# A change to a kernel

A Trainium2 kernel in raw Bass. Each change is traced through the code before it is run; then its result is given, and at the end why.

## The inputs

From the reference program:

~~~python
D_MODEL = 1024
BATCH = 1
SEQ = 256
DEPTH = 2
HEAD_DIM = 64
CHUNK = 64
FOX_HEADS = 4
FOX_BLOCK = 128
GLA_HEADS = 4
GLA_LOWRANK = 16
GLA_TAU = 16.0
RET_HEADS = 4
ROPE_THETA = 10000.0
SSD_HEADS = 8
SSD_GROUPS = 2
SSD_STATE = 64
SSD_CONV = 4
SSD_INNER = SSD_HEADS * HEAD_DIM
SSD_CONV_CH = SSD_INNER + 2 * SSD_GROUPS * SSD_STATE
FOX_W = FOX_HEADS * HEAD_DIM
GLA_W = GLA_HEADS * HEAD_DIM
RET_W = RET_HEADS * HEAD_DIM
N_BRANCH = 4
FFN_HIDDEN = ((8 * D_MODEL + 3 * 256 - 1) // (3 * 256)) * 256
NORM_EPS = 1e-6
IN_SPLITS = (FOX_W, FOX_W, FOX_W, FOX_HEADS,
             GLA_W, GLA_W, GLA_W, GLA_LOWRANK, GLA_W,
             RET_W, RET_W, RET_W, RET_W,
             SSD_INNER, SSD_CONV_CH, SSD_HEADS,
             N_BRANCH * D_MODEL)
N_IN = sum(IN_SPLITS)
N_BRANCHES = 4
BRANCH_WIDTH = D_MODEL // N_BRANCHES
MOBA_HEADS = 4
MOBA_HEAD_DIM = BRANCH_WIDTH // MOBA_HEADS
MOBA_BLOCK = 256
MOBA_TOPK = 3
Q_BLOCK = 128
CONV_WIDTH = 3
DIFF_HEADS = 4
def setup_inputs(seed=0):
    out = dict(first_inputs(seed))
    for name, value in second_inputs(seed + 1).items():
        if name != "x":
            out[name + "_2"] = value
    return out
def setup_inputs(seed=0):
    import zlib
    import numpy as np
    out = dict(_drawn_inputs(seed))
    spreads = {}
    factors = {'fox_qn': 3.825,
     'fox_kn': 5.695,
     'gla_norm': 2.858,
     'ret_norm': 2.851,
     'ssd_conv_b': 3.059,
     'diff_lambda_2': 2.89,
     'ssd_norm': 2.985,
     'diff_subln_g_2': 3.668,
     'pool_scale_2': 2.999,
     'ffn_norm_g_2': 2.861}
    for name, (base, spread) in spreads.items():
        noise = np.random.default_rng([zlib.crc32(name.encode()), seed]).standard_normal(out[name].shape)
        drawn = base * np.exp(spread * noise) if base else spread * noise
        out[name] = jnp.asarray(drawn.astype(out[name].dtype))
    for name, factor in factors.items():
        out[name] = (out[name] * factor).astype(out[name].dtype)
    return out
~~~

## The kernel

This version passes the check below. Parts that the changes do not touch are left out, as marked.

~~~python
import math
from contextlib import ExitStack
import numpy as np
import concourse.bass as bass
from concourse import mybir
F32 = mybir.dt.float32
F32R = mybir.dt.float32r
I32 = mybir.dt.int32
U32 = mybir.dt.uint32
ALU = mybir.AluOpType
ACT = mybir.ActivationFunctionType
AX = mybir.AxisListType.X
P = 128
D = 1024
S = 256
KT = D // P
NT = S // P
# ... lines 18 to 25 left out
FB = 256
RAW = 6
HI = 3
# ... lines 29 to 55 left out
    at = 0
# ... lines 57 to 61 left out
    return np.eye(P, dtype=np.float32)
# ... lines 63 to 78 left out
def parameter_block(v):
# ... lines 80 to 85 left out
    one = lambda n: np.ones((P, L1, n), np.float32)
    none = lambda n: np.zeros((P, L1, n), np.float32)
    taps = lambda m: np.concatenate([cols(m[:, w]) for w in range(m.shape[1])], 2)
    half = lambda m: np.concatenate([twice(m), none(1)], 2)
# ... lines 90 to 99 left out
    at, out = 0, []
# ... lines 101 to 123 left out
def block_chunks(wa, wb, wd):
    J = wa.shape[1] // FB
    both = np.concatenate([wa.reshape(D, J, FB), wb.reshape(D, J, FB)], 2).reshape(D, J * 2 * FB)
# ... lines 127 to 177 left out
def program(nc, a, out, stop=99):
    ctx = ExitStack()
    with ctx:
# ... lines 181 to 185 left out
        top = [base + (-base) % 64]
        def sb(name, shape, dtype=F32, at=None):
            size = int(np.prod(shape[1:])) * 4
            if at is None:
                at = top[0]
                top[0] += size + (-size) % 32
                assert top[0] <= base + room, (name, top[0] - base, room)
            return nc.alloc_sbuf_tensor_at(name, shape, dtype, offset=at)
        ring_at = top[0]
# ... lines 195 to 202 stand in the diff
        g_at = top[0]
        gates = sb("gates", [P, NT, 4096])
        ghi = sb("ghi", [P, 2, NT, P], F32R, at=u_at)
        glo = sb("glo", [P, 2, NT, P], F32R, at=u_at + 2048)
        ghi2 = sb("ghi2", [P, 2, NT, P], F32R, at=u_at + 16384)
# ... lines 208 to 213 stand in the diff
        y = sb("y", [P, D], at=u_at + 11264)
        mhi = sb("mhi", [P, KT, S], F32R, at=u_at + 4096)
        mlo = sb("mlo", [P, KT, S], F32R, at=u_at + 16384 + 4096)
        hrow = sb("hrow", [P, NT, D], at=g_at)
        rope_t = sb("rope_t", [P, 3, NT, 8, 32], at=g_at + 8192)
        sq = sb("sq", [P, NT, 512], at=g_at + 16384)
        fgain = sb("fgain", [P, D], at=g_at + 16384)
        NC = max(v[0] + v[1] for v in CST.values())
        cst = sb("cst", [P, NC])
        def C(name, lo_=0, n=None):
            at, w = CST[name]
            return cst[:, at + lo_:at + (w if n is None else lo_ + n)]
        ident_t = sb("ident_t", [P, P])
# ... lines 227 to 236 left out
        nstat = sb("nstat", [P, 8])
        type1_at = top[0]
        nar_at = top[0]
        wsm = sb("wsm", [P, L1, KT, 28])
        wsm_lo = sb("wsm_lo", [P, L1, KT, 28], F32R, at=nar_at)
# ... lines 242 to 247 left out
        E = sb("E", [P, 6, 256])
# ... lines 249 to 269 left out
        top[0] = type1_at
# ... lines 271 to 284 left out
        top[0] = max(type1_end, type2_end)
        ybT = sb("ybT", [P, 2, S], at=u_at + 4 * 2560)
        plT = sb("plT", [P, 2, S], at=u_at + 4 * 2560 + 2048)
        yrows = [[sb(f"y{i}_{part}", [P, 2, S], F32R, at=at_ + 2048 * (part == "lo")) for part in ("hi", "lo")]
                 for i, at_ in ((1, u_at + 28672), (2, u_at + 12288), (3, kq2_at + 4096))]
# ... lines 290 to 328 left out
        if top[0] > base + room:
            raise ValueError("SBUF")
        bank = [ctx.enter_context(nc.psum_tensor(f"bank{i}", [P, 512], F32)) for i in range(8)]
        X = [4, 5, 6, 7]
# ... lines 333 to 336 left out
        def sem(name):
            return ctx.enter_context(nc.semaphore(name))
        full = [sem(f"bank_full{i}") for i in range(8)]
        free = [sem(f"bank_free{i}") for i in range(8)]
        raw_full = [sem(f"raw_full{i}") for i in range(RAW)]
        hi_ready = sem("hi_ready")
        lo_ready = sem("lo_ready")
        w_used = sem("w_used")
        half_done = sem("half_done")
        up_done = sem("branch_half_done")
        x_loaded, cst_loaded, par_loaded = sem("x_loaded"), sem("cst_loaded"), sem("par_loaded")
        narrow_rounded, narrow_split, glab_loaded = sem("narrow_rounded"), sem("narrow_split"), sem("glab_loaded")
        ident_loaded, bias_loaded = sem("ident_loaded"), sem("bias_loaded")
        par2_loaded, rows_out, bias_in, fgain_in, stored = (sem(n) for n in
            ("par2_loaded", "bias_rows_out", "bias_in", "final_gain_in", "stored"))
        narrow_loaded, tiles_set = sem("narrow_loaded"), sem("constant_tiles_set")
        tri_ready = sem("triangles_ready")
        strips_zeroed = sem("strips_zeroed")
        angles_ready, rot_ready, rates_ready = sem("angles_ready"), sem("rotary_ready"), sem("rates_ready")
        lam_summed, lam_exp = sem("lambda_sums"), sem("lambda_exp")
        first_in = [sem(f"first_weights_in{i}") for i in range(3)]
# ... lines 358 to 363 stand in the diff
        rows_gained = sem("rows_gained")
        pick_ready = sem("pick_ready")
        gather_hi = sem("gather_hi")
        normal_out, slots_zeroed, places_ready, slots_filled = (sem(n) for n in
            ("normal_rows_out", "slots_zeroed", "places_ready", "slots_filled"))
        pulsed = sem("pool_pulsed")
        rows_normal, root_ready = sem("rows_normal"), sem("final_root_ready")
        slot_in, xg_in, y_out, rows_back, x_summed = (sem(n) for n in
            ("slot_in", "gathered_rows_in", "expert_rows_out", "expert_rows_back", "x_summed"))
        moe_gain_in = sem("moe_gain_in")
        dve_link, act_link, pool_link = sem("vector_link"), sem("scalar_link"), sem("pool_link")
# ... lines 375 to 380 left out
        T = {name: sem(name) for name in STEPS}
        def at(name, l, n=1):
            return l * STEPS[name] + n
        uses, fulls = [0] * 8, [0] * 8
        USE, FULL, CH, FFB, HALF = {}, {}, {}, {}, {}
        UPS = {}
        def gbank(n, t, k=None):
            return 2 * ((n + (k is not None and k[0] == "mix2")) % 2) + t
# ... lines 389 to 396 left out
        def branch_of(j):
            n, kt = divmod(j, 10)
# ... lines 399 to 401 left out
        def claim(key, *banks, streamed=False):
            for b in banks:
                uses[b] += 1
                USE[key, b] = uses[b]
                if not streamed:
                    fulls[b] += 1
                    FULL[key, b] = fulls[b]
        phases = []
# ... lines 410 to 414 left out
        phases = phases[:2 * stop]
# ... lines 416 to 418 left out
        for k in phases:
# ... lines 420 to 425 left out
            if k[0] in ("mix1", "mix2"):
# ... lines 427 to 439 left out
                if k[0] == "mix1":
                    for i in range(1, ny):
                        claim((k, "yT", i), X[i % 4])
                    for n in range(2):
                        for br in range(4):
                            claim((k, "up", n, br), *up_banks(k, n, br), streamed=True)
# ... lines 446 to 448 left out
                for i in range(4):
                    claim((k, "mT", i), mbank(k, i))
                claim((k, "out"), 0, 1, 2, 3, streamed=True)
# ... lines 452 to 454 left out
            else:
                J = FFJ[k[0]]
                FFB[k] = ffb
                if k[0] == "moe":
                    claim((k, "logits"), X[0])
                    claim((k, "router"), X[0])
                    claim((k, "rank"), X[1])
                    claim((k, "gather"), 2, 3)
                    u0, f0 = list(uses), list(fulls)
                    for j in range(J):
                        claim((k, "U", j), j % 2, streamed=True)
                        if j == J - 1:
                            claim((k, "next"), 2, 3)
                        claim((k, "T", j), j % 2)
                    claim((k, "D"), X[0], X[1], streamed=True)
                    JU, JF = [m - n for m, n in zip(uses, u0)], [m - n for m, n in zip(fulls, f0)]
                    HALF[k, "last"] = len(HALF) + 1
                    claim((k, "turned"), X[2])
                    for b in (2, 3):
                        uses[b], fulls[b] = uses[b] - 1, fulls[b] - 1
                    claim((k, "scatter"), X[2], X[3], 2, 3)
# ... lines 476 to 484 stand in the diff
                    ffb += 2 * J
                    last_x = [(b, USE[(k, "D"), b] + 1) for b in X]
# ... lines 487 to 492 stand in the diff
            return USE[key, b]
        def ev(key, b):
            return USE[key, b] + 1
        def fl(key, b):
            return FULL[key, b]
        def ybank(k, i):
            return X[i % 4] if k[0] == "mix1" else X[2] if i in (0, 2) else X[3]
        def yrow(k, kt, part):
            if k[0] == "mix2" and kt > 1:
                return yrows[kt // 2 - 1][part][:, kt % 2, :]
            return (xhi, xlo)[part][:, 8 + kt if kt < 2 else kt - 2, :]
        def branch_sem(k, j):
            return (w_used, CH[k] + 32 + j // 4 + 1) if j % 4 == 3 else (up_done, UPS[k, j])
        def strips(a):
            return zs[:, a].rearrange("p t (j s) -> p t s j", s=32)
        def walk(eng, J, u0, tr, u1, dn, middle=None, late=lambda: None):
            u0(0, 0, 0)
            u1(0, 0, 1)
            u0(1, 0, 2)
            tr(0, 0)
            u1(1, 0, 3)
            dn(0, 0, 4)
            n = (J - 3) // 2
            def blocks(first, end):
                with eng.Fori(first, end) as it:
                    for j in (1, 2):
                        u0(j + 1, it, 2 + 3 * j)
                        tr(j, it)
                        u1(j + 1, it, 3 + 3 * j)
                        dn(j, it, 4 + 3 * j)
            if middle is None:
                blocks(0, n)
            else:
                blocks(0, n // 2)
                middle()
                blocks(n // 2, n)
            for j in range(1 + 2 * n, J - 1):
                u0(j + 1, 0, 2 + 3 * j)
                tr(j, 0)
                u1(j + 1, 0, 3 + 3 * j)
                dn(j, 0, 4 + 3 * j)
            late()
            tr(J - 1, 0)
            dn(J - 1, 0, 3 * J - 1)
        def job_walk(eng, J, first, last, u0, tr, u1, dn, behind, late, after=lambda j: None):
# ... lines 538 to 575 left out
        def _(sp):
# ... lines 577 to 582 left out
            def fetch(c, src, e=0, per=0):
                if c >= RAW:
                    sp.wait_ge(w_used, c - RAW + 1 + per * e)
                sp.dma_start(raw[:, c % RAW, :], src).then_inc(raw_full[c % RAW], 16)
# ... lines 587 to 618 left out
        def _(pe):
            mm = nc.tensor.matmul
            ident = ident_t[:, :]
            def tr(dst, src):
                return nc.tensor.transpose(dst, src, ident)
            def gemm_half(banks, c, k0, start, stop, it=0, middle=lambda: None):
                s, h = c % RAW, c % HI
                if c > 0:
                    pe.wait_ge(lo_ready, c + 1 + 6 * it)
                for k in range(4):
                    if c == 0 and k < 3:
                        pe.wait_ge(first_lo, k + 1)
                    elif c == 0:
                        pe.wait_ge(lo_ready, 1)
                    if k == 2:
                        middle()
                    for t in range(NT):
                        tok = slice(t * P, t * P + P)
                        wh, wl = (w[:, i, k * 512:k * 512 + 512] for w, i in ((hi, h), (lo, s)))
                        mm(bank[banks[t]][:, :], xhi[:, k0 + k, tok], wh, start=start and k == 0, stop=False)
                        mm(bank[banks[t]][:, :], xlo[:, k0 + k, tok], wh, start=False, stop=False)
                        last = mm(bank[banks[t]][:, :], xhi[:, k0 + k, tok], wl, start=False, stop=stop and k == 3)
                last.then_inc(w_used, 1)
            def gemm_rows(banks, c, lhs, first, final, it=0, by_half=False, by_columns=False, middle=lambda: None):
                s, h = c % RAW, c % HI
                pe.wait_ge(lo_ready, c + 1 + 6 * it)
                def part(k, t, n):
# ... lines 646 to 680 left out
            def norm(k, tiles):
# ... lines 682 to 689 left out
            def next_norm(k):
                if k in NEXT and NEXT[k][2] != "moe":
                    norm(NEXT[k], (0, 1))
            def rest_of_norm(k):
                key = ("norm", k[1], k[0])
                pe.wait_ge(free[X[1]], ev(key, X[1]))
                if READY[key] is not None:
                    norm(key, (2, 3))
# ... lines 698 to 866 left out
            def strip_scores(k, keys, width, r):
                def part(hs, cols, qs, ks, done):
# ... lines 869 to 951 left out
            def mixer(k):
# ... lines 953 to 958 left out
                def branch_pair(br):
# ... lines 960 to 966 left out
                    for n in range(2):
                        banks = up_banks(k, n, br)
                        for b in banks:
                            pe.wait_ge(free[b], use((k, "up", n, br), b))
# ... lines 971 to 978 left out
                        last.then_inc(up_done if n == 0 else w_used, 1)
                def merged_columns(half):
                    pe.wait_ge(T[name], at(name, l, 2 * half + 2))
                    for i in (2 * half, 2 * half + 1):
                        transposes_to((k, "mT", i), mbank(k, i), [u[:, t, (2 * i + j) * P:(2 * i + j + 1) * P] for j in range(2) for t in range(NT)])
                def branches():
                    c = c0 + 2 * nb
                    for j in range(4 * ny):
                        n, br, kt = branch_of(j)
                        banks, starts, ends = up_banks(k, n, br), j == 0 or branch_end(j - 1), branch_end(j)
                        s, h, o = (c + j // 4) % RAW, (c + j // 4) % HI, j % 4 * 512
                        if j % 4 == 0:
                            pe.wait_ge(lo_ready, c + j // 4 + 1)
                        if starts:
                            for b in banks:
                                pe.wait_ge(free[b], use((k, "up", n, br), b))
                        if n == 0 and kt % 2 == 0:
                            pe.wait_ge(free[ybank(k, kt // 2)], ev((k, "yT", kt // 2), ybank(k, kt // 2)))
# ... lines 997 to 1002 left out
                        if j % 4 == 3:
                            last.then_inc(w_used, 1)
                        elif ends:
                            last.then_inc(up_done, 1)
                        if ends and (n, br) == (1, 2):
                            merged_columns(0)
                pe.wait_ge(free[X[0]], ev(("norm", l, k[0]), X[0]))
                for pos in range(2 * nb):
                    n, half = divmod(pos, 2)
                    banks = [gbank(n, t, k) for t in range(NT)]
                    if half == 0:
                        for b in banks:
                            pe.wait_ge(free[b], use((k, "gemm", n), b))
                    gemm_half(banks, c0 + pos_step(k, pos), 4 * half, half == 0, half == 1,
                              middle=(lambda: rest_of_norm(k)) if pos == 0 else (lambda: merged_columns(0)) if not first and pos == 25 else lambda: None)
                    if pos == 0:
                        for i in (2, 3):
                            pe.wait_ge(free[X[i]], ev(("norm", l, k[0]), X[i]))
                        if k == phases[1]:
                            pe.wait_ge(cst_loaded, 16)
                    if pos == 1 and k == phases[1]:
                        b = X[3]
                        pe.wait_ge(bias_loaded, 16 * 3)
                        pe.wait_ge(free[b], use("bias_rows", b))
                        mm(bank[b][0:8, 0:384], tab[0:33, :], onehot[0:33, :], start=True, stop=True).then_inc(full[b], 1)
# ... lines 1028 to 1043 left out
                for b in range(4) if first else range(2):
                    pe.wait_ge(free[b], use((k, "out"), b))
                def other_columns():
                    for b in (2, 3):
                        pe.wait_ge(free[b], use((k, "out"), b))
                for i in range(4):
                    pe.wait_ge(free[mbank(k, i)], ev((k, "mT", i), mbank(k, i)))
                    gemm_rows((0, 1, 2, 3), c, lambda kk, t: (mhi[:, 2 * i + kk, t * P:t * P + P], mlo[:, 2 * i + kk, t * P:t * P + P]),
                              i == 0, i == 3, by_half=i == 3, by_columns=i == 0 and not first,
                              middle=(lambda: next_norm(k)) if i == 3 else (lambda: merged_columns(1)) if i == 1
                              else other_columns if i == 0 and not first else lambda: None)
                    c += 1
            def feed_forward(k, J):
                c0 = CH[k]
                def up(j, it, c, half):
# ... lines 1059 to 1090 stand in the diff
                for i in range(2):
                    b = 2 + i
                    pe.wait_ge(free[b], use((k, "gather"), b))
                    for m in range(4):
                        for t in range(NT):
                            last = mm(bank[b][:, m * P:m * P + P], hrow[:, t, (4 * i + m) * P:(4 * i + m + 1) * P],
                                      pick[:, t, :], start=t == 0, stop=t == NT - 1)
                    last.then_inc(full[b], 1)
            def scatter(k, J, nj):
                last = nj - 1
                def turned():
                    b = X[2]
                    pe.wait_ge(pick_ready, 2)
                    pe.wait_ge(free[b], use((k, "turned"), b))
                    for t in range(NT):
                        done = tr(bank[b][:, t * P:t * P + P], pick_g[:, t, :])
                    done.then_inc(full[b], 1)
                down_rows(k, J, J - 1, 0, 0, nj, between=turned, by_half=True)
                for b, (t, n) in zip((X[2], X[3], 2, 3), ((0, 0), (0, 1), (1, 0), (1, 1))):
                    pe.wait_ge(free[b], use((k, "scatter"), b) + JU[b] * last)
                    pe.wait_ge(free[X[n]], ev((k, "D"), X[n]) + JU[X[n]] * last)
                    mm(bank[b][:, :], pick_t[:, t, :], y[:, n * 512:n * 512 + 512], start=True, stop=True).then_inc(full[b], 1)
            def down_rows(k, J, j, it, o, e, job=None, between=lambda: None, by_half=False):
# ... lines 1114 to 1116 left out
                s, h = c % RAW, c % HI
                pe.wait_ge(lo_ready, c + 1 + 6 * it + 3 * J * e)
                def part(m, n):
                    dst, first, final = bank[X[n]][:, :], j == 0 and m == 0, j == J - 1 and m == 1
# ... lines 1121 to 1131 left out
                last.then_inc(w_used, 1)
            def expert_job(k, J, e, first, last):
                c0, per = CH[k] - 1, 3 * J
                def up(j, it, c, half):
                    b = j % 2
                    if half == 0:
                        pe.wait_ge(free[b], use((k, "U", j), b) + 2 * it + JU[b] * e)
                    if j == 0:
                        pe.wait_ge(free[2 + half], ev((k, "gather"), 2 + half) + JU[2 + half] * e)
                    s, h = (c0 + c) % RAW, (c0 + c) % HI
                    pe.wait_ge(lo_ready, c0 + c + 1 + 6 * it + per * e)
                    for m in range(4):
                        kt, w = 4 * half + m, slice(m * 512, m * 512 + 512)
                        mm(bank[b][:, :], xhi[:, kt, 0:P], hi[:, h, w], start=kt == 0, stop=False)
                        mm(bank[b][:, :], xlo[:, kt, 0:P], hi[:, h, w], start=False, stop=False)
                        last = mm(bank[b][:, :], xhi[:, kt, 0:P], lo[:, s, w], start=False, stop=kt == KT - 1)
                    last.then_inc(w_used, 1)
                def next_rows():
                    pe.wait_ge(xg_in, 16 * e + 16)
                    for i in range(2):
                        b = 2 + i
                        pe.wait_ge(free[b], use((k, "next"), b) + JU[b] * e)
                        for m in range(4):
                            last = tr(bank[b][:, m * P:m * P + P], xg[:, (4 * i + m) * P:(4 * i + m + 1) * P])
                        last.then_inc(full[b], 1)
                def turn(j, it):
                    b = j % 2
                    if last and j == J - 1:
                        return
                    turn_block(j, it)
                def turn_block(j, it):
                    b = j % 2
                    pe.wait_ge(free[b], use((k, "T", j), b) + 2 * it + JU[b] * e)
                    tr(bank[b][:, 0:P], gprod[:, 0, 0:P])
                    tr(bank[b][:, P:2 * P], gprod[:, 0, P:2 * P]).then_inc(full[b], 1)
                def down(j, it, c):
                    if j == 0:
                        for b in (X[0], X[1]):
                            pe.wait_ge(free[b], use((k, "D"), b) + JU[b] * e)
# ... lines 1171 to 1210 left out
        def _(act):
# ... lines 1212 to 1216 left out
            def go(dst, src, f, **kw):
                return nc.scalar.activation(dst, src, f, **kw)
            def conv(c, it=0, eo=0, per=0):
                if c >= END and not per:
                    return
                act.wait_ge(raw_full[c % RAW], 16 * (c // RAW + 1) + 16 * it + 16 * (per // RAW) * eo)
                if c >= HI:
                    act.wait_ge(w_used, c - HI + 1 + 6 * it + per * eo)
                go(hi[:, c % HI, :], raw[:, c % RAW, :], ACT.Copy).then_inc(hi_ready, 1)
# ... lines 1226 to 1236 left out
            def norm(k, n, ready):
# ... lines 1238 to 1246 left out
                def scale():
# ... lines 1248 to 1265 left out
                for i in range(4):
                    b = X[i]
                    act.wait_ge(full[b], fl(k, b))
                    for j in range(2):
                        kt = 2 * i + j
# ... lines 1271 to 1299 left out
            def gemm_out(k, n):
# ... lines 1301 to 1303 left out
                for t in range(NT):
# ... lines 1305 to 1307 left out
                    else:
                        o = (n - mixb) * 512
                        evac((k, "gemm", n), b, gates[:, t, o:o + 512], bank[b][:, :], ACT.Tanh,
                             scale=nstat[:, 6 + t:7 + t])
            def wait_full(key, b):
                act.wait_ge(full[b], fl(key, b))
# ... lines 1314 to 1418 left out
            def work2(k, pos):
# ... lines 1420 to 1422 left out
                if pos in (2, 10):
                    key = (k, "aqk" if pos == 2 else "dqk")
                    for i, scale in ((0, 1.0), (2, 0.125 if pos == 2 else 32 ** -0.5)):
                        b = X[1 if i == 0 else 0]
                        wait_full(key, b)
                        go(kq2[:, i].rearrange("p a b -> p (a b)"), bank[b][:, :], ACT.Copy, scale=scale).then_inc(T["kq2_hi"], 1)
# ... lines 1429 to 1453 left out
            def round_y(k, i):
# ... lines 1455 to 1461 left out
                for j in range(2):
                    kt = 2 * i + j
# ... lines 1464 to 1466 left out
            def round_merged(k, half):
                for i in (2 * half, 2 * half + 1):
                    b = mbank(k, i)
                    wait_full((k, "mT", i), b)
                    go(mhi[:, 2 * i:2 * i + 2, :], bank[b][:, :].rearrange("p (j t) -> p j t", j=2), ACT.Copy,
                       scale=0.5).then_inc(T["m_hi" if k[0] == "mix1" else "m_hi_b"], 1)
            def mixer(k):
# ... lines 1474 to 1476 left out
                for pos in range(2 * nb):
                    if pos > 0 or k == phases[1]:
                        conv(c0 + pos_step(k, pos) + 2)
# ... lines 1480 to 1482 left out
                    if k == phases[1] and pos == 10:
                        rotation()
                    if k == phases[1] and pos == 17:
# ... lines 1486 to 1490 left out
                    if not first and pos in UP_AT:
                        conv(c0 + up_step(UP_AT[pos]) + 2)
                c = c0 + 2 * nb
                if first:
                    for i in range(1, ny):
                        round_y(k, i)
                    for j in range(4 * ny):
                        if j % 4 == 0:
                            conv(c + j // 4 + 2)
                        if branch_end(j) and branch_of(j)[0:2] == (1, 2):
                            round_merged(k, 0)
                c += ny
                for i in range(4):
                    conv(c + i + 2)
                    if i == 1:
                        round_merged(k, 1)
            def feed_forward(k, J):
# ... lines 1508 to 1521 stand in the diff
                    b = 2 + i
                    act.wait_ge(full[b], fl((k, "gather"), b) + JF[b] * e)
                    go(xhi[:, 4 * i:4 * i + 4, 0:P], bank[b][:, :].rearrange("p (m n) -> p m n", m=4), ACT.Copy).then_inc(gather_hi, 1)
            def rows_done(k, J, o, e, by_half=False, halves=(0, 1)):
                for n in halves:
                    if by_half and n == 0:
                        act.wait_ge(half_done, HALF[k, "last"])
                    else:
                        act.wait_ge(w_used, CH[k] - 1 + o + 1 + 3 * J * e)
                    go(y[:, n * 512:n * 512 + 512], bank[X[n]][:, :], ACT.Copy).then_inc(free[X[n]], 1)
            def expert_job(k, J, e, first, last):
                c0, per = CH[k] - 1, 3 * J
                def down(j, it, c):
                    if not (last and j == J - 2):
                        conv(c0 + c + 2, it, e, per)
                def up_done(j, it, c):
                    conv(c0 + c + 2, it, e, per)
                    if j == 0 and not first:
                        rows_done(k, J, 1, e, halves=(0,))
                    act.wait_ge(w_used, c0 + c + 1 + 6 * it + per * e)
                    go(silu[:, 0, :], bank[j % 2][:, 0:FB], ACT.Silu).then_inc(silu_done, 1)
                def turn(j, it):
                    b = j % 2
                    act.wait_ge(full[b], fl((k, "T", j), b) + it + JF[b] * e)
                    go(ghi[:, :, j % 2, :], bank[b][:, 0:FB].rearrange("p (a b) -> p a b", a=2), ACT.Copy).then_inc(ghi_done, 1)
                    if j == 0 and not first:
                        rows_done(k, J, 1, e, halves=(1,))
                job_walk(act, J, first, last, lambda j, it, c: conv(c0 + c + 2, it, e, per), turn, up_done, down, lambda: None, lambda: gathered(k, e + 1))
# ... lines 1550 to 1558 left out
            act.dma_start(ident_t[:, :], a["ident"]).then_inc(ident_loaded, 16)
# ... lines 1560 to 1563 left out
            for k, ready in zip(phases, XREADY):
# ... lines 1565 to 1571 left out
                else:
                    def normalised(t):
                        act.wait_ge(rows_gained, t + 1)
                        go(hnorm[:, t, :], hrow[:, t, :], ACT.Copy, scale=nstat[:, 4 + t:5 + t]).then_inc(rows_normal, 1)
# ... lines 1576 to 1583 left out
                    for t in range(NT):
# ... lines 1585 to 1587 left out
                        go(nstat[:, 4 + t:5 + t], nstat[:, t:t + 1], ACT.Sqrt, scale=1.0 / D, bias=eps1).then_inc(root_ready, 1)
# ... lines 1589 to 1591 left out
        def _(dve):
# ... lines 1593 to 1598 left out
            def conv(c, it=0, eo=0, per=0):
                if c >= END and not per:
                    return
                dve.wait_ge(hi_ready, c + 1 + 6 * it + per * eo)
                V.tensor_tensor(lo[:, c % RAW, :], raw[:, c % RAW, :], hi[:, c % HI, :].bitcast(F32),
                                ALU.subtract).then_inc(lo_ready, 1)
            def conv_first(i):
# ... lines 1606 to 1610 left out
                V.tensor_tensor(lo[:, 0, w], raw[:, 0, w], hi[:, 0, w].bitcast(F32), ALU.subtract).then_inc(first_lo if i < 3 else lo_ready, 1)
            def lo_tiles(b, hi_sem, hi_val, i, gain, row=lambda kt, part: (xhi, xlo)[part][:, kt, :]):
                dve.wait_ge(hi_sem, hi_val)
                for j in range(2):
                    kt = 2 * i + j
# ... lines 1616 to 1620 left out
            def add_to_x(k, n):
                if k[0] in ("mix1", "mix2"):
                    banks, key, end = (0, 1, 2, 3), (k, "out"), CH[k] + (32 + 5 if k[0] == "mix1" else 26 + 4) + 4
                else:
                    banks, key, end = X, (k, "D"), CH[k] + 3 * FFJ[k[0]]
# ... lines 1626 to 1632 left out
            def norm(k, n, before=None):
# ... lines 1634 to 1674 left out
            def wait_full(key, b):
                dve.wait_ge(full[b], fl(key, b))
# ... lines 1677 to 1718 left out
            def convolve(k, i):
# ... lines 1720 to 1727 left out
                for sh in (1, 2, 3):
                    for j in range(2):
                        dst = E[:, 2 * i + j, sh:S]
# ... lines 1731 to 1742 left out
            def split_kq(k, key, n, i, b, scale=None):
                dve.wait_ge(T["kq_hi"], at("kq_hi", k[1], n))
                h, src = kq[:, i].rearrange("p a b -> p (a b)").bitcast(F32), bank[b][:, :]
                dst = kq[:, i + 1].rearrange("p a b -> p (a b)")
# ... lines 1747 to 1891 left out
            def work2(k, pos):
# ... lines 1893 to 1916 left out
                elif pos == 6:
# ... lines 1918 to 1923 left out
                    for sh in (1, 2):
                        for j in range(2):
                            dst = ybT[:, j, sh:S]
# ... lines 1927 to 1988 left out
            def mixer(k):
# ... lines 1990 to 1993 left out
                name, added = ("whole", "merged") if first else ("whole_b", "merged_b")
                def shares(n, br):
                    out_of(k, mixb + 2 * br + n)
                    for t in range(NT):
                        b = up_banks(k, n, br)[t]
                        gg = gates[:, t, br * 1024 + n * 512:br * 1024 + n * 512 + 512]
                        dst = u[:, t, n * 512:n * 512 + 512] if br == 0 else gg
                        V.scalar_tensor_tensor(out=dst, in0=gg, scalar=1.0, in1=bank[b][:, :], op0=ALU.add, op1=ALU.mult).then_inc(free[b], 1)
                def last_sums(n):
                    dve.wait_ge(T[added], at(added, l, 4 * n + 4 if first else 2 * n + 6))
                    for t in range(NT):
                        b = up_banks(k, n, 3)[t]
                        dve.wait_ge(free[b], ev((k, "up", n, 3), b))
                        m = u[:, t, n * 512:n * 512 + 512]
                        V.tensor_tensor(m, m, gates[:, t, 3072 + n * 512:3072 + n * 512 + 512], ALU.add).then_inc(T[name], 1)
                def split_merged(half):
                    for i in (2 * half, 2 * half + 1):
                        b, done = mbank(k, i), "m_hi" if first else "m_hi_b"
                        dve.wait_ge(T[done], at(done, l, i + 1))
                        V.scalar_tensor_tensor(out=mlo[:, 2 * i:2 * i + 2, :], in0=bank[b][:, :].rearrange("p (j t) -> p j t", j=2), scalar=0.5,
                                               in1=mhi[:, 2 * i:2 * i + 2, :].bitcast(F32), op0=ALU.mult, op1=ALU.subtract).then_inc(free[b], 1)
                for pos in range(2 * nb):
# ... lines 2016 to 2033 left out
                    if not first and pos in UP_AT:
                        br = UP_AT[pos]
                        conv(c0 + up_step(br) + 2)
                        dve.wait_ge(up_done, UPS[k, br])
# ... lines 2038 to 2040 left out
                        else:
                            dve.wait_ge(w_used, c0 + up_step(br) + 1)
                            shares(1, br)
                    if not first and pos == 25:
                        split_merged(0)
                        dve.wait_ge(w_used, c0 + up_step(3) + 1)
# ... lines 2047 to 2049 left out
                if first:
                    for i in range(1, ny):
                        split_y(k, i)
                    for j in range(4 * ny):
                        if j % 4 == 0:
                            conv(c0 + pos + j // 4 + 2)
# ... lines 2056 to 2063 left out
                for i in range(4):
                    if i < 3:
                        conv(c0 + pos + ny + i + 2)
                    if first and i == 0:
                        last_sums(1)
                    if i == 1:
                        split_merged(1)
            def feed_forward(k, J):
                c0, f0 = CH[k], FFB[k]
                def down(j, it, c):
# ... lines 2074 to 2093 stand in the diff
                last.then_inc(pick_ready, 1)
            def pick_last(k, e):
                b = X[2]
                for t in range(NT):
                    last = V.tensor_scalar(pick_g[:, t, :], C("slots"), jobpos[:, t, bass.ds(e, 1)], jobgate[:, t, bass.ds(e, 1)],
                                           ALU.is_equal, ALU.mult)
                last.then_inc(pick_ready, 1)
                wait_full((k, "turned"), b)
                V.tensor_copy(pick_t[:, :, :].rearrange("p t n -> p (t n)"), bank[b][:, 0:NT * P]).then_inc(free[b], 1)
            def gathered(k, e, halves=(0, 1)):
                for i in halves:
                    b, rows = 2 + i, slice(4 * i, 4 * i + 4)
                    dve.wait_ge(gather_hi, 2 * e + i + 1)
                    V.tensor_tensor(xlo[:, rows, 0:P], bank[b][:, :].rearrange("p (m n) -> p m n", m=4),
                                    xhi[:, rows, 0:P].bitcast(F32), ALU.subtract).then_inc(free[b], 1)
            def scattered(k, e):
                dve.wait_ge(x_summed, 4 * NT)
                for b, (t, n) in zip((X[2], X[3], 2, 3), ((0, 0), (0, 1), (1, 0), (1, 1))):
                    xx = x[:, t, n * 512:n * 512 + 512]
                    dve.wait_ge(full[b], fl((k, "scatter"), b) + JF[b] * e)
                    V.tensor_tensor(xx, bank[b][:, :], xx, ALU.add).then_inc(free[b], 1)
            def returned(p):
                t, i, n = p // 4, p // 2 % 2, slice(p % 2 * 512, p % 2 * 512 + 512)
# ... lines 2117 to 2121 left out
            def expert_job(k, J, e, first, last):
                c0, per, f0 = CH[k] - 1, 3 * J, FFB[k]
                def down(j, it, c):
# ... lines 2125 to 2134 left out
                def up_done(j, it, c):
# ... lines 2136 to 2142 left out
                    dve.wait_ge(silu_done, f0 + j + 1 + 2 * it + J * e)
                    V.tensor_tensor(gprod[:, 0, :], bank[j % 2][:, FB:2 * FB], silu[:, 0, :], ALU.mult).then_inc(free[j % 2], 1)
                    if last and j == J - 1:
                        V.tensor_tensor(*halves[1], ALU.subtract).then_inc(lo_ready, 1)
                def turn(j, it):
                    dve.wait_ge(ghi_done, f0 + j + 1 + 2 * it + J * e)
                    V.tensor_tensor(glo[:, :, j % 2, :], bank[j % 2][:, 0:FB].rearrange("p (a b) -> p a b", a=2),
                                    ghi[:, :, j % 2, :].bitcast(F32), ALU.subtract).then_inc(free[j % 2], 1)
                job_walk(dve, J, first, last, lambda j, it, c: conv(c0 + c + 2, it, e, per), turn, up_done, down,
                         lambda: return_tables() if first else None, lambda: gathered(k, e + 1), after)
            def route(k):
# ... lines 2154 to 2174 left out
                dve.wait_ge(norm_rstd, len([p for p in phases if p[0] == "norm"]))
                link(V.tensor_tensor(top2[:, :, 1:2], m8[:, :, 1:2], m8[:, :, 0:1], ALU.subtract))
                V.tensor_tensor(top2[:, :, 1:2], top2[:, :, 1:2], nstat[:, 4:6].unsqueeze(2), ALU.mult).then_inc(route_m, 1)
# ... lines 2178 to 2249 left out
            def angles():
# ... lines 2251 to 2255 left out
                A, Kt_, R = ang[:, 0], ang[:, 2], ang[:, 3]
# ... lines 2257 to 2271 left out
                    last = V.tensor_scalar(lam[:, l, 3:4], C("ones", 0, 1), LAM_INIT[l], None, ALU.mult)
# ... lines 2273 to 2443 left out
FFJ = {"ffn1": FH1 // FB, "ffn2": FH1 // FB, "moe": FH2 // FB}
# ... lines 2445 to 2477 left out
~~~

## The check

Each version is built for the chip and then run in the instruction-level simulator with its race detector on. The run must end, and the outputs must be finite and agree with the reference within bounds. A version can fail by a data race, a semaphore race, a deadlock, NaN or inf, wrong values, a read of memory that it has not written, or a refusal by the build. The simulator fills memory that was never written with NaN and refuses most reads of bytes that still belong to an earlier tile. The race detector takes semaphore waits and drains, with what follows from them, as order. Queue order serves between TensorE's matmuls and transposes, except in the row-tile case below; on another engine it does not order a compute instruction's write after an earlier compute instruction's read, whatever the distance. It also counts as data races, when nothing orders them, two engines on one PSUM bank and 32-partition quadrant, reads included; two matmuls from different row tiles of one tiling mode into one bank and quadrant; and two Pool instructions in which different Q7 cores both read or both write the same 16 partitions, the cores being counted from each operand's start partition. A wait on an engine's compute instruction covers its earlier compute instructions. Most reads of SBUF or PSUM bytes last written under another tensor's name are refused, padding included.

## Change 1, to the kernel above

~~~diff
--- before.py
+++ after.py
@@ -195,8 +195,10 @@
         raw = sb("raw", [P, RAW, 2048])
         lo = sb("w_lo", [P, RAW, 2048], F32R, at=ring_at)
         hi = sb("w_hi", [P, HI, 2048], F32R)
+        x_at = top[0]
         xhi = sb("xhi", [P, 10, S], F32R)
         xlo = sb("xlo", [P, 10, S], F32R)
+        xboth = sb("xboth", [P, 2, 10, S], F32R, at=x_at)
         x = sb("x", [P, NT, D])
         u_at = top[0]
         u = sb("u", [P, NT, 4096])
@@ -208,6 +210,8 @@
         glo2 = sb("glo2", [P, 2, NT, P], F32R, at=u_at + 16384 + 2048)
         silu = sb("silu", [P, NT, FB], at=u_at + 4096)
         gprod = sb("gprod", [P, NT, FB], at=u_at + 6144)
+        diag = sb("diag", [P, NT, P], at=u_at + 8192)
+        rstd_row = sb("rstd_row", [P, S], at=u_at + 9216)
         pick = sb("pick", [P, NT, P], at=u_at + 8192)
         pick_g = sb("pick_g", [P, NT, P], at=u_at + 9216)
         pick_t = sb("pick_t", [P, NT, P], at=u_at + 10240)
@@ -358,6 +362,9 @@
         first_hi, first_lo = sem("first_weights_hi"), sem("first_weights_lo")
         norm_rstd, norm_h, norm_hi = sem("norm_rstd"), sem("norm_rows"), sem("norm_hi")
         silu_done, ghi_done = sem("silu_done"), sem("gated_hi")
+        first_block_done, gate_scaled, product_ready, glo_done = (sem(n) for n in
+            ("first_channels_done", "gate_scaled", "gated_product_ready", "gated_lo"))
+        diag_ready = sem("rstd_diagonal_ready")
         route_m, route_e = sem("route_max"), sem("route_exp")
         chosen_ready, routed = sem("chosen_ready"), sem("routed")
         router_rounded, router_split = sem("router_rounded"), sem("router_split")
@@ -476,9 +483,8 @@
                     c += 2
                 else:
                     for j in range(J):
-                        for t in range(NT):
-                            claim((k, "U", j), 2 * (j % 2) + t, streamed=True)
-                            claim((k, "T", j), 2 * (j % 2) + t)
+                        claim((k, "U", j), 0, 1, 2, 3, streamed=True)
+                    claim((k, "R"), X[3])
                     claim((k, "D"), *X, streamed=True)
                     HALF[k, "D"] = len(HALF) + 1
                     c += 3 * J
@@ -487,6 +493,8 @@
         END = c
         READY = dict(zip(phases, XREADY))
         NEXT = dict(zip(phases, phases[1:]))
+        NORMS = {p: i for i, p in enumerate(p for p in phases if p[0] == "norm")}
+        DENSE = {p: i for i, p in enumerate(p for p in phases if p[0] in ("ffn1", "ffn2"))}
         def gated(j):
             return (ghi2, glo2) if j % 2 else (ghi, glo)
         def use(key, b):
@@ -1059,32 +1067,49 @@
                     if j == 0:
                         for i in (2, 3) if half else (0,):
                             pe.wait_ge(free[X[i]], ev(("norm", k[1], k[0]), X[i]))
-                    banks = [gbank(j, t) for t in range(NT)]
-                    if half == 0:
-                        for b in banks:
-                            pe.wait_ge(free[b], use((k, "U", j), b) + 2 * it)
-                    gemm_half(banks, c0 + c, 4 * half, half == 0, half == 1, it,
-                              middle=(lambda: rest_of_norm(k)) if j == 0 and half == 0 else lambda: None)
-                def turn(j, it):
-                    if j < J - 1:
-                        turn_block(j, it)
-                def turn_block(j, it):
-                    for t in range(NT):
-                        b = gbank(j, t)
-                        pe.wait_ge(free[b], use((k, "T", j), b) + 2 * it)
-                        tr(bank[b][:, 0:P], gprod[:, t, 0:P])
-                        tr(bank[b][:, P:2 * P], gprod[:, t, P:2 * P]).then_inc(full[b], 1)
+                    s, h = (c0 + c) % RAW, (c0 + c) % HI
+                    pe.wait_ge(lo_ready, c0 + c + 1 + 6 * it)
+                    def channels(m, kk):
+                        kt, w = 4 * half + kk, slice(kk * 512 + (m % 2) * FB + m // 2 * P, kk * 512 + (m % 2) * FB + m // 2 * P + P)
+                        both = bank[m][:, :].rearrange("p (a b) -> p a b", a=2)
+                        if kt < KT - 1:
+                            mm(both, hi[:, h, w], xboth[:, :, kt, :], start=kt == 0, stop=False)
+                            return mm(bank[m][:, 0:S], lo[:, s, w], xhi[:, kt, :], start=False, stop=False)
+                        mm(bank[m][:, 0:S], lo[:, s, w], xhi[:, kt, :], start=False, stop=False)
+                        return mm(both, hi[:, h, w], xboth[:, :, kt, :], start=False, stop=True)
+                    if j == 0 and half == 0:
+                        for m in range(4):
+                            pe.wait_ge(free[m], use((k, "U", j), m))
+                        for kk in range(4):
+                            if kk == 2:
+                                rest_of_norm(k)
+                            for m in range(4):
+                                last = channels(m, kk)
+                    else:
+                        for m in range(4):
+                            if half == 0:
+                                pe.wait_ge(free[m], use((k, "U", j), m) + 2 * it)
+                            for kk in range(4):
+                                last = channels(m, kk)
+                            if half == 1 and m == 1:
+                                last.then_inc(first_block_done, 1)
+                    last.then_inc(w_used, 1)
+                    if j == 0 and half == 1:
+                        b = X[3]
+                        pe.wait_ge(free[b], use((k, "R"), b))
+                        pe.wait_ge(diag_ready, DENSE[k] + 1)
+                        for t in range(NT):
+                            last = mm(bank[b][:, t * P:t * P + P], C("ones"), diag[:, t, :], start=True, stop=True)
+                        last.then_inc(full[b], 1)
                 def down(j, it, c):
                     if j == 0:
                         for b in X:
                             pe.wait_ge(free[b], use((k, "D"), b))
-                    for t in range(NT):
-                        b = gbank(j, t)
-                        pe.wait_ge(free[b], ev((k, "T", j), b) + 2 * it)
+                    pe.wait_ge(glo_done, FFB[k] + 2 * j + 2 + 4 * it)
                     gh, gl = gated(j)
                     gemm_rows(X, c0 + c, lambda kk, t: (gh[:, kk, t, :], gl[:, kk, t, :]), j == 0, j == J - 1, it, by_half=j == J - 1,
-                              middle=lambda: turn_block(J - 1, 0) if j == J - 2 else next_norm(k) if j == J - 1 else None)
-                walk(pe, J, lambda j, it, c: up(j, it, c, 0), turn, lambda j, it, c: up(j, it, c, 1), down)
+                              middle=(lambda: next_norm(k)) if j == J - 1 else lambda: None)
+                walk(pe, J, lambda j, it, c: up(j, it, c, 0), lambda j, it: None, lambda j, it, c: up(j, it, c, 1), down)
             def gather(k):
                 pe.wait_ge(rows_gained, NT)
                 pe.wait_ge(pick_ready, 1)
@@ -1508,14 +1533,18 @@
                 c0 = CH[k]
                 def up_done(j, it, c):
                     conv(c0 + c + 2, it)
-                    for t in range(NT):
-                        act.wait_ge(w_used, c0 + c + 1 + 6 * it)
-                        go(silu[:, t, :], bank[gbank(j, t)][:, 0:FB], ACT.Silu, scale=nstat[:, 4 + t:5 + t]).then_inc(silu_done, 1)
+                    for m in range(2):
+                        act.wait_ge(gate_scaled, FFB[k] + 2 * j + m + 1 + 4 * it)
+                        go(silu[:, m, :], silu[:, m, :], ACT.Silu).then_inc(silu_done, 1)
+                    if j == J - 1:
+                        rounded(j, it)
+                def rounded(j, it):
+                    for m in range(2):
+                        act.wait_ge(product_ready, FFB[k] + 2 * j + m + 1 + 4 * it)
+                        go(gated(j)[0][:, m, :, :].rearrange("p t n -> p (t n)"), gprod[:, m, :], ACT.Copy).then_inc(ghi_done, 1)
                 def turn(j, it):
-                    for t in range(NT):
-                        b = gbank(j, t)
-                        act.wait_ge(full[b], fl((k, "T", j), b) + it)
-                        go(gated(j)[0][:, :, t, :], bank[b][:, 0:FB].rearrange("p (a b) -> p a b", a=2), ACT.Copy).then_inc(ghi_done, 1)
+                    if j < J - 1:
+                        rounded(j, it)
                 walk(act, J, lambda j, it, c: conv(c0 + c + 2, it) if c else None, turn, up_done, lambda j, it, c: conv(c0 + c + 2, it))
             def gathered(k, e):
                 for i in range(2):
@@ -2074,20 +2103,51 @@
                     if j < J - 1:
                         conv(c0 + c + 2, it)
                 def up_done(j, it, c):
+                    def added(m):
+                        if m == 0:
+                            dve.wait_ge(first_block_done, f0 // 2 + j + 1 + 2 * it)
+                        else:
+                            dve.wait_ge(w_used, c0 + c + 1 + 6 * it)
+                        for i, dst in ((2 * m, silu), (2 * m + 1, gprod)):
+                            V.tensor_tensor(dst[:, m, :], bank[i][:, 0:S], bank[i][:, S:2 * S], ALU.add).then_inc(free[i], 1)
+                    def scaled(m):
+                        for i, dst in ((2 * m + 1, gprod), (2 * m, silu)):
+                            dve.wait_ge(free[i], ev((k, "U", j), i) + 2 * it)
+                            last = V.tensor_tensor(dst[:, m, :], dst[:, m, :], rstd_row[:, :], ALU.mult)
+                        last.then_inc(gate_scaled, 1)
                     conv(c0 + c + 2, it)
-                    for t in range(NT):
-                        b = gbank(j, t)
-                        dve.wait_ge(silu_done, f0 + 2 * j + t + 1 + 4 * it)
-                        V.scalar_tensor_tensor(out=gprod[:, t, :], in0=bank[b][:, FB:2 * FB], scalar=nstat[:, 4 + t:5 + t],
-                                               in1=silu[:, t, :], op0=ALU.mult, op1=ALU.mult).then_inc(free[b], 1)
+                    added(0)
+                    if j > 0:
+                        scaled(0)
+                    added(1)
+                    if j == 0:
+                        b = X[3]
+                        wait_full((k, "R"), b)
+                        V.tensor_copy(rstd_row[:, :], bank[b][:, 0:S]).then_inc(free[b], 1)
+                        dve.wait_ge(free[b], ev((k, "R"), b))
+                        scaled(0)
+                    scaled(1)
+                    if j == J - 1:
+                        products(j, it)
+                def products(j, it):
+                    for m in range(2):
+                        dve.wait_ge(silu_done, f0 + 2 * j + m + 1 + 4 * it)
+                        V.tensor_tensor(gprod[:, m, :], gprod[:, m, :], silu[:, m, :], ALU.mult).then_inc(product_ready, 1)
+                    for m in range(2):
+                        dve.wait_ge(ghi_done, f0 + 2 * j + m + 1 + 4 * it)
+                        gh, gl = (part[:, m, :, :].rearrange("p t n -> p (t n)") for part in gated(j))
+                        V.tensor_tensor(gl, gprod[:, m, :], gh.bitcast(F32), ALU.subtract).then_inc(glo_done, 1)
                 def turn(j, it):
-                    for t in range(NT):
-                        b = gbank(j, t)
-                        dve.wait_ge(ghi_done, f0 + 2 * j + t + 1 + 4 * it)
-                        gh, gl = gated(j)
-                        V.tensor_tensor(gl[:, :, t, :], bank[b][:, 0:FB].rearrange("p (a b) -> p a b", a=2),
-                                        gh[:, :, t, :].bitcast(F32), ALU.subtract).then_inc(free[b], 1)
-                walk(dve, J, lambda j, it, c: conv(c0 + c + 2, it), turn, up_done, down)
+                    if j < J - 1:
+                        products(j, it)
+                def up_begun(j, it, c):
+                    conv(c0 + c + 2, it)
+                    if j == 0:
+                        dve.wait_ge(norm_rstd, NORMS["norm", k[1], k[0]] + 1)
+                        for t in range(NT):
+                            last = V.tensor_scalar(diag[:, t, :], ident_t[:, :], nstat[:, 4 + t:5 + t], None, ALU.mult)
+                        last.then_inc(diag_ready, 1)
+                walk(dve, J, up_begun, turn, up_done, down)
             def pick_first():
                 for t in range(NT):
                     last = V.tensor_scalar(pick[:, t, :], C("slots"), jobpos[:, t, 0:1], nstat[:, 4 + t:5 + t], ALU.is_equal, ALU.mult)
~~~

### Trace

**Step 1. The hunks in order.**
- Allocation: `x_at` is recorded and `xboth` [P, 2, 10, S] F32R is placed at `x_at`, over `xhi` and `xlo`.
- `diag` goes at `u_at + 8192` and `rstd_row` at `u_at + 9216`, over the places of `pick` and `pick_g`.
- Five semaphores are new: `first_block_done`, `gate_scaled`, `product_ready`, `glo_done`, `diag_ready`.
- Claims: `U` now takes banks 0 to 3 per block, the dense `T` is gone, and `R` takes X[3] (bank 7).
- `NORMS` and `DENSE` are index tables.
- TensorE: the up product has weights stationary and `xboth` or `xhi` moving. The turns go, an `R` product comes in, and `down` waits on `glo_done`.
- ScalarE: Silu runs in place on `silu`, and rounding reads `gprod`.
- VectorE: it adds two bank halves, scales by `rstd_row`, multiplies, splits, and builds `diag`.

**Step 2. Does `xboth` cover the right bytes?** `xhi` is 10 · 256 · 4 = 10240 bytes per partition, a multiple of 32, so `xlo` starts at `x_at + 10240`. `xboth[:, 0]` is then `xhi` and `xboth[:, 1]` is `xlo`, with a step of 2560 elements. The layout is exact. With an explicit `at`, `top[0]` does not move, so no space is added.

**Step 3. Who writes `xboth`, under that name, before the first read?** The first read is in the dense up product, block 0, half 0, kt = 0: `mm(both, hi[:, h, w], xboth[:, :, kt, :], start=kt == 0, stop=False)`. The printed writers of activation tiles name the old tensors. `gathered` on ScalarE writes `xhi[:, 4 * i:4 * i + 4, 0:P]`, and `gathered` on VectorE writes `xlo[:, rows, 0:P]`. `lo_tiles` takes its destination row from `(xhi, xlo)[part][:, kt, :]`. The body of the ScalarE norm is left out, but the diff does not touch it, and `xboth` did not exist before the diff, so no unchanged line can write it. Among the added lines `xboth` occurs only in its allocation and in reads of the up product. Every byte of the read was therefore last written under `xhi` or `xlo`. The check refuses most reads of bytes last written under another tensor's name, this matmul's read of `xboth` among them, so this product is refused at the first dense phase. The aliases already in the kernel work otherwise: `w_lo` is written as `lo` from `raw` and then read as `lo`.

**Step 4. Is the operand legal otherwise?** The stationary slice is 128 columns of F32R. For m = 3, kk = 3 it starts at 1536 + 256 + 128 = 1920 and ends at 2048, inside the slot. The moving operand has 2 · 256 = 512 columns and the output is one 2 KiB bank. Partitions come from dim 0. Nothing here stops the build.

**Step 5. Accumulation.** At kt = 0 the `both` product starts the bank and sets bits on all 512 columns. The `lo` product then adds onto columns 0 to 255. For kt = 7 the order flips, and the full-width product carries `stop`. The two halves hold Wh·xh + Wl·xh and Wh·xl, whose sum is the three-term product. In block 0, half 0 the m loop is inside kk, but each m has its own bank, so no group clears another's bits.

**Step 6. The adding instruction.** `V.tensor_tensor(dst[:, m, :], bank[i][:, 0:S], bank[i][:, S:2 * S], ALU.add)` has both tensor inputs in PSUM. The Trainium skill's PSUM page says that a VectorE instruction may take at most one tensor input from PSUM, and that with two the chip reads the second as zeros and reports no error. On the chip the Wh·xl term would be lost in every dense block. Whether the builder refuses the form is not shown by any printed line. This is a second certain fault: a wrong value on the chip, or a build refusal if the builder tests for it. In the run, it comes after the TensorE read of step 3, since `added(0)` waits for `first_block_done`.

**Step 7. Can the new waits deadlock?** Block 0: VectorE does its conv, waits for `norm_rstd`, builds `diag` and raises `diag_ready`. TensorE runs half 0 and half 1, raising `first_block_done` at m = 1 and `w_used` at m = 3, and then waits for `diag_ready` at `DENSE[k] + 1`, already raised. `R` fills bank 7. VectorE copies it, scales both blocks and raises `gate_scaled` to f0 + 1 and f0 + 2. ScalarE raises `silu_done` twice, VectorE raises `product_ready` twice, ScalarE raises `ghi_done` and VectorE raises `glo_done` to f0 + 2, which is what `down(0)` waits for. A middle block, j = 1 on trip it = 1, wants f0 + 2 + 2 + 4 = f0 + 8; blocks 0 to 3 give 8. The last block does products inside `up_done` on VectorE and `rounded` inside `up_done` on ScalarE, so both sides agree. No cycle appears.

**Step 8. Do MoE jobs skew the counters?** They raise `silu_done` and `ghi_done`, but not the new ones. That matters only if a dense phase follows a MoE one. `route` waits for `norm_rstd` at the count of all norm phases, so the only MoE phase comes after every norm. The bases hold, `f0 // 2` included, because dense phases advance `ffb` by 2J.

**Step 9. Reuse of buffers.** `added(0)` of block j + 1 rewrites `silu[:, 0]` and `gprod[:, 0]`. In `walk`, `turn(j)` precedes `up_done(j + 1)`, and `products(j)` waited for `ghi_done`, so ScalarE has finished its reads. VectorE's own last read of `gprod` in the `gl` subtraction is followed by an `added` write whose `first_block_done` or `w_used` wait does not come from VectorE. TensorE raises `first_block_done` for j + 1 in u1(j + 1), which stands before `dn(j)`, so its `glo_done` wait covers only block j - 1. The previous VectorE instruction may lack a wait: the intervening conv waits for `hi_ready` only. A write after an earlier read on one queue is thus a possible data race. It lies later than step 3.

**Step 10. `diag` and `rstd_row`.** Both are written under their own names before they are read. `pick` and `pick_g` are rewritten under their names in the MoE phase. The ones constant's width is in a left-out table and is not guessed at.

**Step 11. Weighing.** Three places stand: the `xboth` read of bytes owned by `xhi` and `xlo`, the two PSUM inputs, and the possible race of step 9. The `xboth` read is met first in the run, on every schedule, because the additions need its products. A build refusal over the two PSUM inputs would come earlier, but no printed line shows such a test. The forecast is a refused read at the first dense up product.

Verdict before the run: it reads memory that it has not written, or goes out of bounds (chance of passing: 3 in 100).

### Result

The version was refused by the build.

~~~text
AssertionError: tensor_tensor: in0 and in1 cannot both be in PSUM; an instruction reads at most one non-scalar input from PSUM (copy one to SBUF first)
  line 2150, in feed_forward: walk(dve, J, up_begun, turn, up_done, down)
  line 518, in walk: u1(0, 0, 1)
  line 2119, in up_done: added(0)
  line 2112, in added: V.tensor_tensor(dst[:, m, :], bank[i][:, 0:S], bank[i][:, S:2 * S], ALU.add).then_inc(free[i], 1)
~~~

## Trying a fix

Step 6 found it: the message names `in0` and `in1`, here `bank[i][:, 0:S]` and `bank[i][:, S:2 * S]`, both PSUM. Its line 2112 is that added `V.tensor_tensor`. One half must reach SBUF first. Steps 3 and 9 name faults behind it, mended too.

~~~diff
--- before.py
+++ after.py
@@ -196,8 +196,6 @@
         lo = sb("w_lo", [P, RAW, 2048], F32R, at=ring_at)
         hi = sb("w_hi", [P, HI, 2048], F32R)
-        x_at = top[0]
-        xhi = sb("xhi", [P, 10, S], F32R)
-        xlo = sb("xlo", [P, 10, S], F32R)
-        xboth = sb("xboth", [P, 2, 10, S], F32R, at=x_at)
+        xboth = sb("xboth", [P, 2, 10, S], F32R)
+        xhi, xlo = xboth[:, 0], xboth[:, 1]
         x = sb("x", [P, NT, D])
         u_at = top[0]
@@ -366,4 +364,5 @@
             ("first_channels_done", "gate_scaled", "gated_product_ready", "gated_lo"))
         diag_ready = sem("rstd_diagonal_ready")
+        half_copied = sem("channel_half_copied")
         route_m, route_e = sem("route_max"), sem("route_exp")
         chosen_ready, routed = sem("chosen_ready"), sem("routed")
@@ -2110,5 +2109,7 @@
                             dve.wait_ge(w_used, c0 + c + 1 + 6 * it)
                         for i, dst in ((2 * m, silu), (2 * m + 1, gprod)):
-                            V.tensor_tensor(dst[:, m, :], bank[i][:, 0:S], bank[i][:, S:2 * S], ALU.add).then_inc(free[i], 1)
+                            V.tensor_copy(dst[:, m, :], bank[i][:, 0:S]).then_inc(half_copied, 1)
+                            dve.wait_ge(half_copied, 2 * f0 + 4 * j + i + 1 + 8 * it)
+                            V.tensor_tensor(dst[:, m, :], bank[i][:, S:2 * S], dst[:, m, :], ALU.add).then_inc(free[i], 1)
                     def scaled(m):
                         for i, dst in ((2 * m + 1, gprod), (2 * m, silu)):
@@ -2117,4 +2118,6 @@
                         last.then_inc(gate_scaled, 1)
                     conv(c0 + c + 2, it)
+                    if j > 0:
+                        dve.wait_ge(glo_done, f0 + 2 * j + 4 * it)
                     added(0)
                     if j > 0:
~~~

Each addition now takes one PSUM input, after a wait for its copy; four copies a block match `2 * f0 + 4 * j + i + 1 + 8 * it`. `xhi` and `xlo` become views of `xboth`, so names agree, and the `glo_done` wait orders the rewrite of `gprod` after its last read. Risks: left-out uses of `xhi` that need a tensor, the width of `C("ones")`, the semaphore total, and races on left-out lines. Passing is somewhat likelier than not. Chance of passing: 66 in 100.

The patched version passed the check.

The run confirms that the patched version builds and passes the check; it was not run on a chip. The patch cures the fault and keeps the change's product, at the price of one copy and one wait on VectorE per addition. Waiting for both splits before `added(0)` is more order than `gprod[:, 0, :]` needs. No run tested the `xboth` views or the `glo_done` wait alone, so neither is proven necessary. The views leave every byte in its place, so that part of the patch answers only the check's rule about names.

## Why change 1 failed

The deciding rule is the limit on VectorE's tensor inputs from PSUM, which the build enforces and the Trainium skill's PSUM page states for the chip. Before the change the dense phase kept to it: `V.scalar_tensor_tensor` read `bank[b][:, FB:2 * FB]` beside `silu[:, t, :]` and the scalar `nstat[:, 4 + t:5 + t]`, both in SBUF.

On a chip. The build refuses this version, so no program exists and nothing reaches a chip.

The trace in hindsight. Step 6 found the cause, and step 11 ranked it wrongly. Step 6 says "Whether the builder refuses the form is not shown by any printed line", and step 11 put the `xboth` read first on that ground. The check lists a refusal by the build among the failures, and the build precedes the simulator. `bank[i]` twice in one call, with `bank` from `nc.psum_tensor`, breaks a stated hardware rule, and the message shows that the build tests for it. So nothing ran: step 6's claim that the fault comes after the read of step 3 in the run, step 11's "met first in the run, on every schedule" and the verdict are false.

Step 3's name fault was not run. It rests on the check's rule about another tensor's name. The patched version does not have it: `xhi` and `xlo` are now views of the one tensor `xboth`.

Step 9's possible race was not run either. It narrows to `gprod[:, 0, :]`: before `added(1)`, `scaled(0)` waits on VectorE's own `free[i]`, for every block after the first. The patched version orders it with `dve.wait_ge(glo_done, f0 + 2 * j + 4 * it)`, which covers both splits of the block before.

To carry over. When a change gives a VectorE instruction two tensor inputs, check the memory of each: two in PSUM are refused by the build, while a pointer scalar does not count. Rank such an operand fault ahead of any fault that only the simulator can meet.
